# A change to a kernel

A Trainium2 kernel in Tile for eight cores. Each change is traced through the code before it is run; then its result is given, and at the end why.

## The inputs

From the reference program:

~~~python
D_MODEL = 1024
BATCH = 1
SEQ = 512
DEPTH = 1
N_META = 16
N_HEADS = 8
N_KV_HEADS = 2
HEAD_DIM = 128
Q_PER_KV = N_HEADS // N_KV_HEADS
ATTN_WIDTH = N_HEADS * HEAD_DIM
KV_WIDTH = N_KV_HEADS * HEAD_DIM
WINDOW = 128
BLOCK = 128
LRU_WIDTH = D_MODEL
LRU_BLOCKS = 8
LRU_BLOCK_DIM = LRU_WIDTH // LRU_BLOCKS
CONV_WIDTH = 4
LRU_C = 8.0
N_GROUPS = 4
EXPERTS_PER_GROUP = 4
N_EXPERTS = N_GROUPS * EXPERTS_PER_GROUP
TOP_K = 2
EXPERT_FF = 512
N_BRANCHES = 2
IN_WIDTH = ATTN_WIDTH + 2 * KV_WIDTH + 2 * LRU_WIDTH + N_BRANCHES * D_MODEL
IN_SPLITS = (ATTN_WIDTH, ATTN_WIDTH + KV_WIDTH, ATTN_WIDTH + 2 * KV_WIDTH,
             ATTN_WIDTH + 2 * KV_WIDTH + LRU_WIDTH, ATTN_WIDTH + 2 * KV_WIDTH + 2 * LRU_WIDTH)
EPS = 1e-6
NEG_INF = -1e30
kernel_name = 'hybrid_rglru_swa_hmoe_encoder_block'
~~~

The reference program's inputs, by name, type and shape, before any split over the cores:

~~~text
x: bfloat16 [1, 512, 1024]
meta_tokens: bfloat16 [16, 1024]
norm_mix_g: bfloat16 [1, 1024]
w_in: bfloat16 [1, 1024, 5632]
conv_w: bfloat16 [1, 4, 1024]
conv_b: bfloat16 [1, 1024]
lru_w_a: bfloat16 [1, 2, 8, 128, 128]
lru_b_a: bfloat16 [1, 2, 1024]
lru_w_x: bfloat16 [1, 2, 8, 128, 128]
lru_b_x: bfloat16 [1, 2, 1024]
lru_lambda: bfloat16 [1, 2, 1024]
attn_sink: bfloat16 [1, 8]
w_attn_branch: bfloat16 [1, 1024, 1024]
w_rec_branch: bfloat16 [1, 1024, 1024]
w_out: bfloat16 [1, 1024, 1024]
norm_ffn_g: bfloat16 [1, 1024]
w_group: bfloat16 [1, 1024, 4]
b_group: bfloat16 [1, 4]
w_router: bfloat16 [1, 1024, 16]
b_router: bfloat16 [1, 16]
moe_w_gate: bfloat16 [1, 16, 1024, 512]
moe_w_up: bfloat16 [1, 16, 1024, 512]
moe_w_down: bfloat16 [1, 16, 512, 1024]
final_norm_g: bfloat16 [1024]
~~~

## The kernel

This version passes the check below. Parts that the changes do not touch are left out, as marked.

~~~python
import numpy as np
from concourse import mybir
import concourse.bass as bass
from concourse.libnrt import PhysicalAddress
from concourse.replica_groups import get_dma_mask_from_physical, logical_to_physical_core_id
FP = mybir.dt.float32
BF = mybir.dt.bfloat16
AF = mybir.ActivationFunctionType
OP = mybir.AluOpType
AX = mybir.AxisListType
CORES = ("core_a", "core_b", "hbm")
NCORE = 8
D = 1024
KT = 8
T = 528
META = 16
REAL = 512
OWN = 64
EPS = 1e-6
NF = 12
def input_shard_spec():
    return {
        "conv_w": (None, None, CORES),
        "conv_b": (None, CORES),
        "lru_w_a": (None, None, CORES, None, None),
        "lru_w_x": (None, None, CORES, None, None),
        "lru_b_a": (None, None, CORES),
        "lru_b_x": (None, None, CORES),
        "lru_lambda": (None, None, CORES),
        "attn_sink": (None, CORES),
        "moe_w_gate": (None, CORES, None, None),
        "moe_w_up": (None, CORES, None, None),
        "moe_w_down": (None, CORES, None, None),
    }
def _const_table():
    p = np.arange(128)
    tri = (p[:, None] < p[None, :]).astype(np.float64)
    sel = (p[:, None] % 16 == np.arange(16)[None, :]).astype(np.float64)
    tab = np.concatenate([tri, sel], axis=1)
    import ml_dtypes
    return tab.astype(ml_dtypes.bfloat16)
def kernel(tc, ins, outs):
    nc = tc.nc
    out = outs[0]
    x, meta, w_in = ins["x"], ins["meta_tokens"], ins["w_in"]
    const_dram = nc.inline_tensor(_const_table(), name="consts")
    slope_dram = nc.inline_tensor(
        np.repeat(-np.exp2(-(np.arange(8, dtype=np.float32) + 1.0))[:, None], 128, axis=1).astype(np.float32),
        name="slopes")
    pid = nc.sync.partition_id()
    pid_v = nc.vector.partition_id()
    pid_p = nc.gpsimd.partition_id()
    with (
        tc.sbuf_pool(name="sb", bufs=1) as sb,
        tc.psum_pool(name="ps2", bufs=2) as ps2,
        tc.psum_pool(name="ps1", bufs=4) as ps1,
    ):
        def S(shape, dt, name, tag=None, bufs=None):
            if tag is None:
                return sb.tile(shape, dt, name=name)
            return sb.tile(shape, dt, name=name, tag=tag, bufs=bufs)
        def F(shape, dt, name):
            return S(shape, dt, name, tag="f", bufs=NF)
        def P1(shape, dt=FP):
            return ps1.tile(shape, dt, name="bank")
        def P2():
            return ps2.tile([128, 2, 512], FP, name="bank2")
        xb = S([128, 8, D], BF, "xb")
        dA, dB = xb[:, 0, :], xb[:, 1, :]
        dA = dA.rearrange("p (r c t) -> p r c t", r=8, c=2)
        dB = dB.rearrange("p (r c t) -> p r c t", r=8, c=2)
        dG = xb[:, 2:4, :].bitcast(FP).rearrange("p h (r c t) -> p (h r) c t", r=4, c=2)
        nall = xb[:, 4:8, :]
        gall = S([128, 4, 17], FP, "gall")
        wall = S([128, 4, 16], FP, "wall")
        cdk = S([128, 8, REAL], BF, "cdk")
        kvall = cdk[:]
        groups = [list(range(NCORE))]
        with tc.collective(
            replica_groups=groups, sems=13,
            shared_outs=[t[:] for t in (xb, gall, wall, cdk)],
        ) as cc:
            def send(dst, src, sem, **pattern):
                inc = cc.remote_dma_broadcast_einops(dst[:], src[:], remote_sem=sem, **pattern)
                cc.wait_inc(sem, inc, acquire=[dst[:]])
            TO_OWNER = "R (S b) a f -> S (R b) a f"
            def send_cols(dst, src, sem):
                send(dst.rearrange("p r c t -> p r (c t)"), src.rearrange("p r c t -> p r (c t)"), sem,
                     rearrange="R p S f -> S p R f")
            grp = pid // 4
            xall = S([128, 4, D], BF, "xall", "xx", 1)
            mt = S([META, D], BF, "meta", "f", NF)
            nc.scalar.dma_start(out=mt[:], in_=meta[:, :])
            vg = S([8, 128], BF, "vg")
            nc.scalar.dma_start(out=vg[:], in_=ins["norm_mix_g"][0, :].rearrange("(k p) -> k p", p=128))
            def xhalf(h):
                nc.sync.dma_start(out=xall[:, :, h * 512:(h + 1) * 512],
                                  in_=x[0, :, h * 512:(h + 1) * 512].rearrange("(i p) f -> p i f", p=128))
            xhalf(0)
            nslope = S([128, 1], FP, "nslope")
            nc.sync.dma_start(out=nslope[:], in_=slope_dram[bass.ds(pid, 1), :].rearrange("o p -> p o"))
            xhalf(1)
            xt = [xall[:, i, :] for i in range(4)]
            def wcols(name, col):
                t = S([128, KT, 128], BF, name, name, 1)
                nc.sync.dma_start(
                    out=t[:], in_=w_in[0, :, bass.ds(col, 128)].rearrange("(k p) n -> p k n", p=128))
                return t
            w_xr = wcols("w_xr", pid * 128 + 1536)
            mseg = S([128, 128], BF, "mseg")
            nc.sync.dma_start(out=mseg[:], in_=meta[:, :].rearrange("m (s f) -> (m s) f", f=128))
            w_k = wcols("w_k", grp * 128 + 1024)
            w_v = wcols("w_v", grp * 128 + 1280)
            lw = S([128, 4, 128], BF, "lw")
            for dr in range(2):
                nc.sync.dma_start(out=lw[:, 2 * dr, :], in_=ins["lru_w_a"][0, dr, 0, :, :])
                nc.sync.dma_start(out=lw[:, 2 * dr + 1, :], in_=ins["lru_w_x"][0, dr, 0, :, :])
            w_q = wcols("w_q", pid * 128)
            w_yr = wcols("w_yr", pid * 128 + 2560)
            w_g = S([128, KT, 2, 128], BF, "w_g")
            for c in range(2):
                nc.sync.dma_start(
                    out=w_g[:, :, c, :],
                    in_=w_in[0, :, bass.ds(pid * 128 + 3584 + 1024 * c, 128)].rearrange("(k p) n -> p k n", p=128))
            def wfull(name, src, after=None):
                t = S([128, KT, D], BF, name, "big", 3)
                if after is not None:
                    nc.vector.tensor_copy(t[0:1, 0, 0:1], after)
                nc.sync.dma_start(out=t[:], in_=src[0, :, :].rearrange("(k p) n -> p k n", p=128))
                return t
            vs = S([27, 128], BF, "vs")
            ct = S([128, 144], BF, "consts_sb")
            tri, sel = ct[:, 0:128], ct[:, 128:144]
            sinkb = S([128, 1], BF, "sinkb")
            wr = S([128, KT, 20], BF, "wr")
            bb = S([OWN, 20], BF, "bb")
            nc.sync.dma_start(out=ct[:], in_=const_dram[:, :])
            nc.sync.dma_start(out=wr[:, :, 0:4], in_=ins["w_group"][0, :, :].rearrange("(k p) n -> p k n", p=128))
            nc.sync.dma_start(out=wr[:, :, 4:20], in_=ins["w_router"][0, :, :].rearrange("(k p) n -> p k n", p=128))
            nc.sync.dma_start(out=bb[:, 0:4], in_=ins["b_group"][0:1, :].broadcast_to([OWN, 4]))
            nc.sync.dma_start(out=bb[:, 4:20], in_=ins["b_router"][0:1, :].broadcast_to([OWN, 16]))
            hres = S([OWN, D], BF, "hres")
            for a in range(4):
                nc.sync.dma_start(out=hres[16 * a:16 * a + 16, :], in_=x[0, bass.ds(pid * 16 + a * 128, 16), :])
            def wpart(t, src, ks, after=None):
                if after is not None:
                    nc.vector.tensor_copy(t[0:1, ks.start, 0:1], after)
                nc.sync.dma_start(out=t[:, ks, :], in_=src.rearrange("(k p) n -> p k n", p=128)[:, ks, :])
            Wr = S([128, KT, D], BF, "Wr", "big", 3)
            wpart(Wr, ins["w_rec_branch"][0, :, :], slice(0, 2))
            PE_, ACT_, DVE_, POOL_ = (mybir.EngineType.PE, mybir.EngineType.Activation, mybir.EngineType.DVE,
                                      mybir.EngineType.Pool)
            def warm(n, lhsT, rhs):
                pw = P1([128, 512])
                for _ in range(n):
                    nc.tensor.matmul(pw[:lhsT.shape[-1], :], lhsT, rhs, start=True, stop=True)
            def halves(ap):
                return ap.rearrange("p (j n) -> p j n", j=2)
            with tc.manual_schedule(engines={PE_, ACT_, DVE_, POOL_}):
                wide = S([128, 512], BF, "wide")
                nc.vector.memset(wide[:], 1.0)
                prime = S([128, 4], FP, "prime")
                nc.scalar.activation(prime[:, 0:1], wide[:, 0:1], AF.Square)
                identt = S([128, 128], BF, "ident")
                ident = identt[:]
                onesb = S([128, 128], BF, "onesb")
                nc.gpsimd.memset(onesb[:], 1.0)
                nc.gpsimd.affine_select(out=ident, in_=onesb[:], compare_op=OP.is_equal, fill=0.0,
                                        base=0, pattern=[[-1, 128]], channel_multiplier=1)
                ones = S([128, 128], FP, "ones")
                nc.gpsimd.memset(ones[:], 1.0)
                nhalf = S([128, 8], FP, "nhalf")
                nc.gpsimd.memset(nhalf[:], -0.5)
                epsb = S([128, 1], FP, "epsb")
                nc.gpsimd.memset(epsb[:], EPS)
                ss = S([128, 2, 8], FP, "ss")
                nc.gpsimd.memset(ss[:], 0.0)
                hot = S([10, 5, 128], BF, "hot")
                nc.gpsimd.memset(hot[:], 1.0)
                nc.gpsimd.affine_select(out=hot[:], in_=hot[:], compare_op=OP.is_ge, fill=0.0,
                                        base=0, pattern=[[-2, 5], [0, 128]], channel_multiplier=1)
                nc.gpsimd.affine_select(out=hot[:], in_=hot[:], compare_op=OP.is_ge, fill=0.0,
                                        base=1, pattern=[[2, 5], [0, 128]], channel_multiplier=-1)
                sel8 = S([128, META], FP, "sel8")
                nc.gpsimd.affine_select(out=sel8[:], in_=ones[:, 0:META], compare_op=OP.is_ge, fill=0.0,
                                        base=0, pattern=[[-8, META]], channel_multiplier=1)
                nc.gpsimd.affine_select(out=sel8[:], in_=sel8[:], compare_op=OP.is_ge, fill=0.0,
                                        base=7, pattern=[[8, META]], channel_multiplier=-1)
                idf = S([128, 128], FP, "idf")
                nc.gpsimd.tensor_copy(idf[:], ident)
                nc.gpsimd.dma_start(out=vs[0:4, :], in_=ins["conv_w"][0, :, :])
                nc.gpsimd.dma_start(out=vs[4:5, :], in_=ins["conv_b"][0:1, :])
                nc.gpsimd.dma_start(out=vs[5:7, :], in_=ins["lru_lambda"][0, :, :])
                nc.gpsimd.dma_start(out=vs[7:9, :], in_=ins["lru_b_a"][0, :, :])
                nc.gpsimd.dma_start(out=vs[9:11, :], in_=ins["lru_b_x"][0, :, :])
                nc.gpsimd.dma_start(out=vs[11:19, :], in_=ins["norm_ffn_g"][0, :].rearrange("(k p) -> k p", p=128))
                nc.gpsimd.dma_start(out=vs[19:27, :], in_=ins["final_norm_g"].rearrange("(k p) -> k p", p=128))
                nc.gpsimd.dma_start(out=sinkb[:], in_=ins["attn_sink"][0:1, 0:1].broadcast_to([128, 1]))
                xrp = S([128, T + 4], FP, "xrp")
                nc.gpsimd.memset(xrp[:, 0:2], 0.0)
                nc.gpsimd.memset(xrp[:, 2 + T:3 + T], 0.0)
                bi_i = F([128, 384], mybir.dt.int32, "bi_i")
                nc.gpsimd.iota(bi_i[:], pattern=[[-1, 384]], base=128, channel_multiplier=1)
                bias = S([128, 416], FP, "bias")
                nc.gpsimd.memset(bias[:, 0:16], 0.0)
                nc.gpsimd.memset(bias[:, 400:416], 0.0)
                bmid = bias[:, 16:400]
                nc.gpsimd.tensor_copy(bmid, bi_i[:])
                warm(6, wide[:, 0:128], wide[:])
                gT = S([128, KT], FP, "gT")
                pgv = P1([128, 128], BF)
                nc.tensor.transpose(pgv[:, 0:8], vg[:], ident[:8, :8])
                junk = F([128, D], BF, "junk")
                junk2 = F([128, D], BF, "junk2")
                msum = S([128, 1], FP, "msum")
                rinv = S([128, 8], FP, "rinv")
                sm = S([128, 27], FP, "sm")
                spt = S([128, 16], FP, "spt")
                g23 = sm[:, 11:27].rearrange("p (j k) -> p j k", j=2)
                lam = sm[:, 5:7]
                Rr = F([128, T], FP, "Rr")
                rinvT = S([10, 128], BF, "rinvT")
                rhl = S([128, 5, 2], BF, "rhl")
                nhl = S([128, 2, KT, T], BF, "nhl", "zz", 1)
                nh = [nhl[:, 0, k, :] for k in range(KT)]
                nl = [nhl[:, 1, k, :] for k in range(KT)]
                nown = S([128, 2, KT, 128 + META], BF, "nown", "nown", 1)
                j_p, j_v = pid_p % 4, pid_v % 4
                zx = P2()
                pr = P2()
                def half(i, h):
                    return xall[:, i, h * 512:(h + 1) * 512]
                def sq_act(i, h):
                    nc.scalar.activation(junk[:, 0:512], half(i, h), AF.Square, accum_out=ss[:, h, i:i + 1])
                def sq_dve(i, h):
                    nc.vector.scalar_tensor_tensor(junk2[:, 0:512], half(i, h), 1.0, half(i, h), op0=OP.mult, op1=OP.mult,
                                                   accum_out=ss[:, h, i:i + 1])
                pts = {}
                def trans(k):
                    pts[k] = P1([128, 512], BF)
                    for i in range(4):
                        nc.tensor.transpose(pts[k][:, i * 128:(i + 1) * 128], xt[i][:, k * 128:(k + 1) * 128], ident)
                def split(k):
                    split_h(k)
                    split_l(k)
                def split_h(k):
                    nc.scalar.activation(nh[k][:, META:T], pts[k][:], AF.Identity, scale=gT[:, k:k + 1])
                def split_l(k):
                    nc.vector.scalar_tensor_tensor(nl[k][:, META:T], pts[k][:], gT[:, k:k + 1], nh[k][:, META:T],
                                                   op0=OP.mult, op1=OP.subtract)
                def mm_x(k):
                    for src in (nh, nl):
                        for j in range(2):
                            nc.tensor.matmul(zx[:, j, 0:264], w_xr[:, k, :], src[k][:, j * 264:(j + 1) * 264],
                                             start=(k == 0 and src is nh), stop=(k == KT - 1 and src is nl))
                def own_copy(kk):
                    for c in range(2):
                        nc.gpsimd.tensor_copy(nown[:, c, kk, 0:128], nhl[:, c, kk, bass.ds(j_p * 128 + META, 128)])
                sq_dve(2, 0)
                nc.vector.tensor_copy(gT[:], pgv[:, 0:8])
                pmt = P1([128, KT, META], BF)
                for k in range(KT):
                    nc.tensor.transpose(pmt[:, k, :], mt[:, k * 128:(k + 1) * 128], ident[:META, :META])
                gm = S([128, KT, META], FP, "gm")
                nc.vector.tensor_tensor(gm[:], pmt[:], gT[:].rearrange("p (k o) -> p k o", o=1).broadcast_to([128, KT, META]),
                                        op=OP.mult)
                sq_act(0, 0)
                sq_dve(3, 0)
                trans(0)
                trans(1)
                trans(2)
                trans(3)
                split(0)
                split(1)
                nc.scalar.copy(nhl[:, 0, :, 0:META], gm[:])
                nc.vector.tensor_tensor(nhl[:, 1, :, 0:META], gm[:], nhl[:, 0, :, 0:META], op=OP.subtract)
                split(2)
                sq_act(1, 0)
                nc.scalar.activation(junk[:, 0:128], mseg[:], AF.Square, accum_out=msum[:])
                sq_dve(2, 1)
# ... lines 281 to 286 left out
                pms = P1([128, 128])
                nc.tensor.matmul(pms[:META, 0:1], sel8[:], msum[:], start=True, stop=True)
                nc.vector.tensor_copy(ss[:META, 0, 4:5], pms[:META, 0:1])
                nc.vector.tensor_scalar(rinv[:], ss[:, 0, :], 1.0 / D, EPS, op0=OP.mult, op1=OP.add)
# ... lines 291 to 316 left out
                for i in range(4):
                    nc.tensor.matmul(pr[:, 0, i * 128:(i + 1) * 128], hot[:, i, :], rinvT[:], start=True, stop=True)
                nc.tensor.matmul(pr[:, 1, 0:META], hot[:, 4, :], rinvT[:, 0:META], start=True, stop=True)
                nc.scalar.copy(Rr[:, META:T], pr[:, 0, :])
                nc.vector.tensor_copy(Rr[:, 0:META], pr[:, 1, 0:META])
# ... lines 322 to 337 left out
                for i in range(4):
                    st = S([128, 401], FP, f"st{i}", "st", 4)
                    W_ = (min(3, i + 1) - max(0, i - 1) + 1) * 128 + META
# ... lines 341 to 351 left out
                def kc(f):
                    for k in range(KT):
                        for c in range(2):
                            f(k, c, (k, c) == (0, 0), (k, c) == (KT - 1, 1))
# ... lines 356 to 362 left out
                def mm_q(ks):
                    for k in ks:
                        for src in (nh, nl):
                            nc.tensor.matmul(zq[:], w_q[:, k, :], src[k][:, META:T],
                                             start=(k == 0 and src is nh), stop=(k == KT - 1 and src is nl))
# ... lines 368 to 389 left out
                nc.vector.scalar_tensor_tensor(skv[:, 3, :], pv[:, 0:128], rj[:], skv[:, 2, :], op0=OP.mult, op1=OP.subtract)
                send(kvall.rearrange("p r (c n) -> p r c n", c=4), skv, cc.sems[7], repeat="R p c n -> S p R c n")
                wpart(Wr, ins["w_rec_branch"][0, :, :], slice(2, 4), skv[0:1, 3, 0:1])
                wpart(Wr, ins["w_rec_branch"][0, :, :], slice(4, 8), skv[0:1, 3, 0:1])
# ... lines 394 to 431 left out
                def mm_y(ks):
                    for k in ks:
                        for src in (nh, nl):
                            nc.tensor.matmul(zy[:], w_yr[:, k, :], src[k][:, META:T],
                                             start=(k == 0 and src is nh), stop=(k == KT - 1 and src is nl))
                mm_y(range(0, 6))
                pvm = ps2.tile([META, 2, 128], BF, name="bank2")
# ... lines 439 to 471 left out
                def by_owner(ap):
                    return ap.rearrange("p (a s b) -> p s a b", s=8, b=16)
                def owners(t, c, a0=0, a1=4):
                    return t[:, :, c, 16 * a0:16 * a1].rearrange("p s (a b) -> p s a b", b=16)
# ... lines 476 to 478 left out
                def scores(i):
# ... lines 480 to 492 left out
                    W_ = nk + META
# ... lines 494 to 502 left out
                def recip(i):
                    mx = pend[i][1]
                    nc.vector.reciprocal(mx[:, 3:4], mx[:, 2:3])
                def scale_p(i, st, mx, segs, b0, nb_):
                    W_ = nb_ * 128 + META
                    nc.scalar.activation(st[:, 0:W_], st[:, 0:W_], AF.Identity, scale=mx[:, 3:4])
                def probs(i, st, mx, segs, b0, nb_):
                    pT = P1([128, 4, 128])
                    Ph = S([128, 4, 128], BF, f"Ph{i}", "Ph", 2)
                    Pl = S([128, 4, 128], BF, f"Pl{i}", "Pl", 2)
                    for si, (so, sn) in enumerate(segs):
                        nc.tensor.transpose(pT[:sn, si, :], st[:, so:so + sn], idf[:])
                    nc.scalar.copy(Ph[:, 0:nb_, :], pT[:, 0:nb_, :])
                    nc.scalar.copy(Ph[:META, nb_, :], pT[:META, nb_, :])
                    nc.vector.tensor_tensor(Pl[:, 0:nb_, :], pT[:, 0:nb_, :], Ph[:, 0:nb_, :], op=OP.subtract)
                    nc.vector.tensor_tensor(Pl[:META, nb_, :], pT[:META, nb_, :], Ph[:META, nb_, :], op=OP.subtract)
                    return Ph, Pl
                def weigh(i, PP, st, mx, segs, b0, nb_):
                    if i % 2 == 0:
                        po_t[i // 2] = P1([128, 256])
                    po = po_t[i // 2][:, (i % 2) * 128:(i % 2) * 128 + 128]
                    nseg = len(segs)
                    full = [(n, si) for n in range(3) for si in range(nseg - 1)] + [(n, nseg - 1) for n in range(3)]
                    for n, si in full:
                        cp, cv = combos[n]
                        so, sn = segs[si]
                        vv = (vm[:, 0, :], vm[:, 1, :]) if si == nseg - 1 else (kv[:, b0 + si, 2, :], kv[:, b0 + si, 3, :])
                        nc.tensor.matmul(po, vv[cv], PP[cp][:sn, si, :], start=(n, si) == full[0], stop=(n, si) == full[-1])
                def attn_out(n):
                    src = by_owner(po_t[n][:])
                    h_, l_ = owners(sA, 0, 2 * n, 2 * n + 2), owners(sA, 1, 2 * n, 2 * n + 2)
                    nc.scalar.copy(h_, src)
                    nc.vector.tensor_tensor(l_, src, h_, op=OP.subtract)
                sG = S([128, 8, 2, 64], FP, "sG", "sg", 1)
                zg = []
                def gate(c, ks):
                    if not zg:
                        zg.append(P2())
                    for k in ks:
                        for src in (nh, nl):
                            nc.tensor.matmul(zg[0][:, c, :], w_g[:, k, c, :], src[k][:, META:T],
                                             start=(k == 0 and src is nh), stop=(k == KT - 1 and src is nl))
                zr = [F([128, REAL], FP, f"zr{c}") for c in range(2)]
                def gate_r(c):
                    nc.vector.tensor_tensor(zr[c][:], zg[0][:, c, :], Rr[:, META:T], op=OP.mult)
                def gate_act(c):
                    nc.scalar.activation(owners(sG, c), by_owner(zr[c][:]), AF.Tanh, scale=0.5)
# ... lines 550 to 564 left out
                def decay_in(dr, eng):
                    eng.tensor_tensor(tp_t[dr][:], tp_t[dr][:], ix_t[dr][:], op=OP.mult)
                def recur(dr):
                    a, u = a_t[dr], tp_t[dr]
                    h = F([128, T], FP, f"hd_scan{dr}")
                    if dr == 0:
                        nc.vector.tensor_tensor_scan(h[:], a[:], u[:], 0.0, op0=OP.mult, op1=OP.add)
                    else:
                        nc.vector.tensor_tensor_scan(h[:, ::-1], a[:, ::-1], u[:, ::-1], 0.0, op0=OP.mult, op1=OP.add)
                    hs.append(h)
# ... lines 575 to 605 left out
                nc.vector.tensor_tensor(owners(sB, 1), by_owner(rg[:]), owners(sB, 0), op=OP.subtract)
                send_cols(dB, sB[:], cc.sems[1])
                Wg = [S([128, KT, 512], BF, f"Wg{e}", tag, 1) for e, tag in ((0, "wg0"), (1, "xx"))]
                wpart(Wg[0], ins["moe_w_gate"][0, 0, :, :], slice(0, 4), sB[0:1, 7, 1, 0:1])
# ... lines 610 to 617 left out
                attn_out(1)
                send_cols(dA, sA[:], cc.sems[0])
                wpart(Wg[1], ins["moe_w_gate"][0, 1, :, :], slice(0, 4), sA[0:1, 7, 1, 63:64])
                gate_r(0)
# ... lines 622 to 624 left out
                nc.scalar.activation(prime[:, 2:3], sG[:, 0, 1, 0:1], AF.Sqrt, bias=epsb[:], scale=0.0)
                send_cols(dG, sG[:], cc.sems[2])
                wpart(Wg[1], ins["moe_w_gate"][0, 1, :, :], slice(4, 8), sG[0:1, 7, 1, 63:64])
            def moe(name, src, k, n, tag, bufs, after=None, eng=nc.vector):
                t = S([128, 2, k, n], BF, name, tag, bufs)
                for e in range(2):
                    if after is not None:
                        eng.tensor_copy(t[0:1, e, 0, 0:1], after)
                    nc.sync.dma_start(out=t[:, e, :, :], in_=src[0, e, :, :].rearrange("(k p) n -> p k n", p=128))
                return [t[:, 0, :, :], t[:, 1, :, :]]
            HV = (slice(0, 4), slice(4, 8))
            def mm64(pp, W, hl, ms, ks, fresh=True):
                for m in ms:
                    for k in ks:
                        for c in range(2):
                            nc.tensor.matmul(pp[m // 4][:, m % 4, :], W[:, k, m * 128:(m + 1) * 128], hl[:, k, c, :],
                                             start=fresh and m % 4 == 0 and k == 0 and c == 0,
                                             stop=m % 4 == 3 and k == KT - 1 and c == 1)
            def banks64():
                return [P1([128, 4, 64]), P1([128, 4, 64])]
            def gain(j, n=OWN):
                return g23[:, j, :].rearrange("p (k o) -> p k o", o=1).broadcast_to([128, KT, n])
            with tc.manual_schedule(engines={PE_, ACT_, DVE_, POOL_}):
# ... lines 648 to 658 left out
                for n, hv in enumerate(HV):
                    nc.tensor.matmul(pd[n], ident2[:], xTo[:, hv, :], start=True, stop=False)
                for n, hv in enumerate(HV):
                    nc.vector.scalar_tensor_tensor(m1[:, hv, :], dG[:, hv, 0, :], 1.0, pb[n][:], op0=OP.add, op1=OP.mult)
# ... lines 663 to 665 left out
                    if n == 0:
                        for m in range(8):
                            mm64(pd, Wo, mhl, (m,), range(0, 4), False)
                mm64(pd, Wo, mhl, range(0, 4), range(4, KT), False)
                mm64(pd, Wo, mhl, range(4, 8), range(4, KT), False)
                nc.gpsimd.memset(xb[0:OWN, 2:4, :], 0.0)
                u = F([128, 8, 64], FP, "un")
# ... lines 673 to 678 left out
                def hidden(n):
                    hv = HV[n]
                    nc.vector.tensor_tensor(u[:, hv, :], pd[n], ghalf[:, hv].rearrange(
                        "p (k o) -> p k o", o=1).broadcast_to([128, 4, OWN]), op=OP.mult)
                    nc.scalar.copy(uh[:, hv, :], u[:, hv, :])
                    nc.scalar.activation(sq2[:, hv, :], pd[n], AF.Square, scale=0.5)
                def sumsq(n):
                    for k in range(4 * n, 4 * n + 4):
                        nc.tensor.matmul(ppr[:OWN, 0:1], sq2[:, k, :], onesb[:, 0:1], start=k == 0, stop=k == KT - 1)
                def turn(n):
                    ptn = P1([128, 512], BF)
                    for k in range(4):
                        nc.tensor.transpose(ptn[:OWN, k * 128:(k + 1) * 128], uh[:, 4 * n + k, :], ident)
                    return ptn
                def logits(n):
                    for k in range(4 * n, 4 * n + 4):
                        for c in (uh, ul):
                            nc.tensor.matmul(plg[:OWN, 0:20], c[:, k, :], wr[:, k, :], start=k == 0 and c is uh,
                                             stop=k == KT - 1 and c is ul)
                def low(n):
                    nc.vector.tensor_tensor(ul[:, HV[n], :], u[:, HV[n], :], uh[:, HV[n], :], op=OP.subtract)
                incs = []
                def half(n):
                    ch = slice(n * 512, n * 512 + 512)
                    incs.append(cc.remote_dma_broadcast_einops(
                        nall[:, :, ch], nb[:, ch], remote_sem=cc.sems[3],
                        repeat="R (a b) f -> S (R b) a f", sizes=dict(a=4, b=16)))
                hidden(0)
                pt0 = turn(0)
# ... lines 708 to 722 left out
                half(1)
                cc.wait_inc(cc.sems[3], sum(incs), acquire=[nall])
                warm(8, uh[:, 7, :], Wg[1][:, 0, :])
                L_ = S([OWN, 20], FP, "L")
                nc.vector.scalar_tensor_tensor(L_[:], plg[:OWN, 0:20], r2, bb[:], op0=OP.mult, op1=OP.add)
                tk = S([OWN, 16], FP, "tk")
                BIG = 1e30
# ... lines 730 to 740 left out
                def low_of(n):
                    nc.vector.scalar_tensor_tensor(h1hl[:, 1, HV[n]], pd[n], 0.5, h1hl[:, 0, HV[n]],
                                                   op0=OP.mult, op1=OP.subtract)
# ... lines 744 to 747 left out
                top = S([OWN, 8], FP, "top")
                nc.vector.max(out=top[:], in_=E1f)
                nc.vector.tensor_scalar(sel1[:, 0:16], E1f, top[:, 1:2], 0.5, op0=OP.is_ge, op1=OP.mult)
                send(gall, sel1, cc.sems[4], repeat="R (a b) f -> S (R b) a f", sizes=dict(a=4, b=16))
                nc.vector.tensor_tensor(tk[:, 3:4], top[:, 0:1], top[:, 1:2], op=OP.subtract)
                nc.scalar.activation(tk[:, 4:5], tk[:, 3:4], AF.Tanh, scale=0.5)
                gA1 = S([OWN, 16], FP, "gA1")
                nc.vector.scalar_tensor_tensor(gA1[:], E1f, top[:, 0:1], sel1[:, 0:16], op0=OP.is_ge, op1=OP.subtract)
                low_of(0)
                low_of(1)
                warm(3, uh[:, 6, :], Wg[1][:, 0, :])
                pyT = {}
                TQ = (slice(0, 32), slice(32, 64))
                def base(q):
                    if q == 0:
                        pyT[q] = [P2(), P2()]
                        pyT["s"] = [pyT[q][0][:, 1, :], pyT[q][1][:, 1, :]]
                        pyT[q] = [t[:, 0, 0:128].rearrange("p (m c) -> p m c", m=4) for t in pyT[q]]
                    else:
                        pyT[q] = [P1([128, 4, 32])[:], P1([128, 4, 32])[:]]
                    for n, hv in enumerate(HV):
                        for c in range(2):
                            nc.tensor.matmul(pyT[q][n], ident, h1hl[:, c, hv, TQ[q]], start=c == 0, stop=False)
                msk = S([128, 4, 2], BF, "msk")
                nc.vector.tensor_scalar(msk[:], gall[:, :, bass.ds(pid_v * 2, 2)], 0.0, None, op0=OP.is_gt)
                far = S([128, 4, 2], FP, "far")
                nc.vector.tensor_scalar(far[:], gall[:, :, bass.ds(pid_v * 2, 2)], 0.0, 10000.0, op0=OP.is_le, op1=OP.mult)
                nc.vector.reciprocal(tk[:, 5:6], tk[:, 2:3])
                gts = S([OWN, 16], FP, "gts")
                nc.vector.scalar_tensor_tensor(gA1[:], gA1[:], tk[:, 4:5], sel1[:, 0:16], op0=OP.mult, op1=OP.add)
                nc.vector.tensor_scalar(gts[:], gA1[:], tk[:, 5:6], None, op0=OP.mult)
                send(wall, gts, cc.sems[12], repeat="R (a b) f -> S (R b) a f", sizes=dict(a=4, b=16))
                gh = S([128, 4, 2], FP, "gh")
                nc.gpsimd.tensor_scalar(gh[:], wall[:, :, bass.ds(pid_p * 2, 2)], 0.5, None, op0=OP.mult)
                ppos = P1([128, 4, 2])
                for a in range(4):
                    for b in range(a + 1):
                        nc.tensor.matmul(ppos[:, a, :], tri if b == a else onesb[:], msk[:, b, :], start=b == 0, stop=b == a)
                base(0)
                warm(1, uh[:, 5, :], Wg[1][:, 0, :])
                pos = S([128, 4, 2], FP, "pos")
                nc.vector.tensor_tensor(pos[:], far[:], ppos[:], op=OP.add)
                Wd = moe("Wd", ins["moe_w_down"], 4, D, "big", 3, pos[0:1, 0, 0:1], nc.gpsimd)
            cb = S([128, 4, D], BF, "cb", "big", 3)
            cmax = S([1, 1], mybir.dt.int32, "cmax")
            def count():
                mall = S([128, 4, 16], BF, "mall")
                nc.vector.tensor_scalar(mall[:], gall[:, :, 0:16], 0.0, None, op0=OP.is_gt)
                pcn = P1([128, 512])
                for a in range(4):
                    nc.tensor.matmul(pcn[0:1, 0:16], onesb[:, 0:1], mall[:, a, :], start=a == 0, stop=a == 3)
                nc.vector.tensor_reduce(cmax[:], pcn[0:1, 0:16], axis=AX.X, op=OP.max)
            def moe_pass(n):
                tg = f"_{n}"
                ps_ = pos
                if n:
                    ps_ = S([128, 4, 2], FP, "pos" + tg)
                    nc.vector.tensor_scalar(ps_[:], pos[:], -128.0 * n, None, op0=OP.add)
                Pm = F([128, 4, 2, 128], BF, "Pm" + tg)
                Pg = F([128, 4, 2, 128], BF, "Pg" + tg)
                for e in range(2):
                    for a in range(4):
                        nc.vector.tensor_scalar(Pm[:, a, e, :], iota[:], ps_[:, a, e:e + 1], gall[:, a, 16:17],
                                                op0=OP.is_equal, op1=OP.mult)
                for e in range(2):
                    for a in range(4):
                        nc.gpsimd.tensor_scalar(Pg[:, a, e, :], iota[:], ps_[:, a, e:e + 1], gh[:, a, e:e + 1],
                                                op0=OP.is_equal, op1=OP.mult)
                XT = S([128, 2, 8, 128], BF, "XT" + tg, "sg", 1)
                for e in range(2):
                    for j in range(2):
                        px = P1([128, 4, 128])
                        for a in range(4):
                            for jj in range(4):
                                dt_ = 4 * j + jj
                                nc.tensor.matmul(px[:, jj, :], nall[:, a, dt_ * 128:(dt_ + 1) * 128],
                                                 Pm[:, a, e, :], start=a == 0 and jj == 0, stop=a == 3 and jj == 3)
                        if j == 0:
                            nc.scalar.copy(XT[:, e, 0:4, :], px[:])
                        else:
                            nc.vector.tensor_copy(XT[:, e, 4:8, :], px[:])
                if n == 0:
                    count()
                hds = []
                for e in range(2):
                    pg, pu = P1([128, 4, 128]), P1([128, 4, 128])
                    for W, dst in ((Wg[e], pg), (Wu[e], pu)):
                        for m in range(4):
                            for k in range(KT):
                                nc.tensor.matmul(dst[:, m, :], W[:, k, m * 128:(m + 1) * 128],
                                                 XT[:, e, k, :], start=k == 0, stop=k == KT - 1)
                    hd = S([128, 4, 128], BF, f"hd{e}" + tg, f"hd{e}", 1)
                    th = F([128, 4, 128], FP, f"th{e}" + tg)
                    nc.scalar.activation(th[:], pg[:], AF.Tanh, scale=0.5)
                    nc.vector.scalar_tensor_tensor(th[:], th[:], 1.0, pg[:], op0=OP.add, op1=OP.mult)
                    nc.vector.tensor_tensor(hd[:], th[:], pu[:], op=OP.mult)
                    hds.append(hd)
                nc.scalar.activation(prime[:, 1:2], th[:, 0, 0:1], AF.Sqrt, bias=epsb[:], scale=0.0)
                if n == 0:
                    holder.append(nc.values_load(cmax[:], min_val=0, max_val=REAL))
                GT, Y = [], []
                for e in range(2):
                    ptg = P1([128, 4, 128], BF)
                    for a in range(4):
                        nc.tensor.transpose(ptg[:, a, :], Pg[:, a, e, :], ident)
                    gte = S([128, 4, 128], BF, f"GT{e}" + tg, f"GT{e}", 1)
                    nc.scalar.copy(gte[:], ptg[:])
                    GT.append(gte)
                for e in range(2):
                    ye = F([128, D], BF, f"Y{e}" + tg)
                    for h in range(2):
                        py = P1([128, 512])
                        for m in range(4):
                            nc.tensor.matmul(py[:], hds[e][:, m, :], Wd[e][:, m, h * 512:(h + 1) * 512],
                                             start=m == 0, stop=m == 3)
                        if h == 0:
                            nc.scalar.copy(ye[:, 0:512], py[:])
                        else:
                            nc.vector.tensor_copy(ye[:, 512:1024], py[:])
                    Y.append(ye)
                for a in range(4):
                    for h in range(2):
                        ch = slice(h * 512, h * 512 + 512)
                        pc = P1([128, 512])
                        for e in range(2):
                            nc.tensor.matmul(pc[:], GT[e][:, a, :], Y[e][:, ch], start=e == 0, stop=e == 1)
                        if n > 1:
                            nc.vector.tensor_tensor(cb[:, a, ch], cb[:, a, ch], pc[:], op=OP.add)
                        elif h == 1:
                            nc.scalar.copy(cb[:, a, ch], pc[:])
                        else:
                            nc.vector.tensor_copy(cb[:, a, ch], pc[:])
            of = [S([32, D], BF, f"of{q}", ("w_xr", "w_q")[q], 1) for q in range(2)]
            def exchange(dst, s):
                for q in range(2):
                    inc = 0
                    for a in (2 * q, 2 * q + 1):
                        inc += cc.remote_dma_broadcast_einops(dst[:, a:a + 1, :], cb[:, a:a + 1, :],
                                                              remote_sem=cc.sems[s + q], rearrange=TO_OWNER)
                    cc.wait_inc(cc.sems[s + q], inc, acquire=[dst[:, 2 * q:2 * q + 2, :]])
            def finish(parts, tg):
                v2 = S([128, 2, 8, 32], BF, "v2" + tg, "w_yr", 1)
                sq3 = F([128, 2, 8, 32], BF, "sq3" + tg)
                r3 = S([32, 2, 2], FP, "r3" + tg)
                pss, pf = {}, {}
                def total(q):
                    for m in range(8):
                        for a in range(2):
                            for n, cd in enumerate(parts):
                                nc.tensor.matmul(pyT[q][m // 4][:, m % 4, a * 16:(a + 1) * 16],
                                                 cd[:, 2 * q + a, m * 128:(m + 1) * 128], sel, start=False,
                                                 stop=m % 4 == 3 and a == 1 and n == len(parts) - 1)
                def squared(q, n):
                    nc.scalar.activation(sq3[:, q, HV[n]], pyT[q][n], AF.Square)
                def scaled(q, n):
                    nc.vector.tensor_tensor(v2[:, q, HV[n]], pyT[q][n], gain(1, 32)[:, HV[n], :], op=OP.mult)
                def rows(q):
                    pss[q] = pyT["s"][q]
                    for k in range(KT):
                        nc.tensor.matmul(pss[q][:32, 0:1], sq3[:, q, k, :], onesb[:, 0:1], start=k == 0, stop=k == KT - 1)
                    nc.scalar.activation(r3[:, q, 0:1], pss[q][:32, 0:1], AF.Sqrt, bias=epsb[:32, :], scale=1.0 / D)
                    nc.vector.reciprocal(r3[:, q, 1:2], r3[:, q, 0:1])
                def turned(q):
                    pf[q] = [P1([128, 384], BF), P1([128, 640], BF)]
                    for k in range(KT):
                        n, c = (0, k) if k < 3 else (1, k - 3)
                        nc.tensor.transpose(pf[q][n][:32, c * 128:(c + 1) * 128], v2[:, q, k, :], ident)
                def gather(q):
                    r = r3[:, q, 1:2]
                    nc.scalar.activation(of[q][:, 0:384], pf[q][0][:32, :], AF.Identity, scale=r)
                    nc.vector.tensor_scalar(of[q][:, 384:1024], pf[q][1][:32, :], r, None, op0=OP.mult)
                with tc.manual_schedule(engines={PE_, ACT_, DVE_, POOL_}):
                    total(0)
                    base(1)
                    for q in range(2):
                        if q:
                            total(q)
                        for n in range(2):
                            squared(q, n)
                            scaled(q, n)
                        rows(q)
                        turned(q)
                        gather(q)
            def to_root():
                for arm in tc.SwitchCoreId([POOL_]):
                    rank = arm.logical % NCORE
                    phys = [logical_to_physical_core_id(arm.logical - rank + r, arm.node_id_4) for r in range(NCORE)]
                    root = PhysicalAddress.from_phys(phys[0], node_id=arm.node_id_4)
                    masks = [get_dma_mask_from_physical(p, phys[0]) for p in phys]
                    for q in range(2):
                        part = xb[32 * q:32 * q + 32]
                        cc.remote_dma(part[:, rank, :], of[q][:], remote_sem=cc.sems[8 + q], pid=root.pnc,
                                      routing_id=root.rid, dma_engine_mask=masks[rank])
                    if rank == 0:
                        for q in range(2):
                            cc.wait_inc(cc.sems[8 + q], sum(m.bit_count() for m in masks), acquire=[xb[32 * q:32 * q + 32]])
            holder = []
            moe_pass(0)
            cd = cdk[:].rearrange("p (a c) n -> p a (c n)", c=2)
            exchange(cd, 5)
            with tc.If(holder[0] > 128, preferred_fallthrough_block=False, label="more") as more:
                for n in range(1, 4):
                    moe_pass(n)
                exchange(xb[:, 0:4, :], 10)
                finish([cd, xb[:, 0:4, :]], "_x")
                to_root()
            with more.Else():
                cc.rebase()
                finish([cd], "_0")
                to_root()
            for a in range(4):
                nc.sync.dma_start(
                    out=out[0, a * 128:(a + 1) * 128, :].rearrange("(s b) f -> b s f", s=8),
                    in_=xb[16 * a:16 * a + 16, :, :])
~~~

## The check

Each version is built for the chip and then run in the instruction-level simulator with its race detector on. The run must end, and the outputs must be finite and agree with the reference within bounds. A version can fail by a data race, a semaphore race, a deadlock, NaN or inf, wrong values, a read of memory that it has not written, or a refusal by the build. The simulator fills memory that was never written with NaN and refuses most reads of bytes that still belong to an earlier tile. Tile gives a tile its slot at its first write; tiles of one tag take their slots in the order in which the code first writes them, while other ready work may be reordered; a deadlock over slots is found when the kernel is built. The race detector takes semaphore waits and drains, with what follows from them, as order. Queue order serves between TensorE's matmuls and transposes, except in the row-tile case below; on another engine it does not order a compute instruction's write after an earlier compute instruction's read, whatever the distance. It also counts as data races, when nothing orders them, two engines on one PSUM bank and 32-partition quadrant, reads included; two matmuls from different row tiles of one tiling mode into one bank and quadrant; and two Pool instructions in which different Q7 cores both read or both write the same 16 partitions, the cores being counted from each operand's start partition. A wait on an engine's compute instruction covers its earlier compute instructions. Most reads of SBUF or PSUM bytes last written under another tensor's name are refused, padding included.

## Change 1, to the kernel above

~~~diff
--- before.py
+++ after.py
@@ -945,7 +945,7 @@
             moe_pass(0)
             cd = cdk[:].rearrange("p (a c) n -> p a (c n)", c=2)
             exchange(cd, 5)
-            with tc.If(holder[0] > 128, preferred_fallthrough_block=False, label="more") as more:
+            with tc.If(holder[0] > 0, preferred_fallthrough_block=False, label="more") as more:
                 for n in range(1, 4):
                     moe_pass(n)
                 exchange(xb[:, 0:4, :], 10)
~~~

### Trace

1. The diff has one hunk, in the condition of `tc.If`: `holder[0] > 128` becomes `holder[0] > 0`. No tile, tag, bank, semaphore, shape or index is rewritten. What changes is which already-built block runs: `moe_pass(1..3)`, `exchange(xb[:, 0:4, :], 10)`, `finish([cd, xb[:, 0:4, :]], "_x")` and `to_root()`, or the Else.

2. What is `holder[0]`? `count()` reduces with `OP.max` over 16 counts of chosen tokens into int32 `cmax`, and `values_load(cmax[:], min_val=0, max_val=REAL)` reads it. `sel1` marks two experts for each of 512 tokens, so the counts sum to at least 1024 and the maximum is at least 64. The condition is true on every run.

3. Can cores disagree about the branch? `mall` uses `gall[:, :, 0:16]`, which every core receives whole through `send(gall, ...)`. All eight therefore count the same numbers and enter the If. No rank waits on semaphores 10 or 11 for a peer that took the Else.

4. Are the values right with counts of 128 or less? An expert's positions are 0..127 for chosen tokens. Others get 10000 from `far` plus a count. In pass 1 `ps_ = pos - 128`: chosen tokens fall to -128..-1, others stay at 9872 or more. Pass 3 subtracts 384: at most -257, or at least 9616. Taking `iota` as a 0..127 row (its lines are left out), nothing matches, so `Pm` and `Pg` are zero.

5. Zero flows through finitely: `XT` = 0, `pg` = `pu` = 0, tanh(0) = 0, `th` = (0+1)*0 = 0, `hd` = 0, `Y` = 0, `pc` = 0. If some count exceeds 128, the same passes carry the remaining tokens and the original condition would have run them too.

6. Does `cb` keep pass 0's sums and count them twice? For n = 1, `if n > 1` is false, so `nc.scalar.copy` (h = 1) and `nc.vector.tensor_copy` (h = 0) overwrite all 4 x 1024 columns. Passes 2 and 3 add on top. Pass 0 was already sent to `cd`. Thus `cd` holds pass 0 and `xb[:, 0:4, :]` the rest, and `total` sums both through `parts`.

7. Does the overwrite of `cb` hit the first exchange's source? That send is a traced read of `cb[:, a:a+1, :]`, and the copies are traced writes of the same tile, so Tile supplies the wait, across the If as well.

8. Is all of `xb[:, 0:4, :]` written before `total` reads it? `exchange` loops q = 0, 1 with a in (0,1) and (2,3). `TO_OWNER` fills (R b) = 8*16 = 128 partitions. `wait_inc` on `cc.sems[10]` and `[11]` acquires columns 0:2 and 2:4. `sems=13` allows 0..12; 10 and 11 appear in no other printed line.

9. Do those sends land on bytes still in use? Columns 0..3 held `dA`, `dB` and `dG`. Their readers, such as the `m1` line on `dG`, and the memset of `xb[0:OWN, 2:4, :]` precede `moe_pass(0)`. A peer's exchange also needs this core's part of `gall`, sent later than hidden and its `m1` inputs. The remaining order is taken to be the collective's ready handling on the shared `xb`.

10. Could `to_root` overwrite root's `xb[0:64, 0:4, :]` while root's `total` still reads it? This access is specific to the branch. Peers have root's partials, but root's PE may still be reading. Ordering needs root's readiness, given after its traced reads. `cc.remote_dma` goes through the same `cc` object with `acquire=[xb[32 * q:32 * q + 32]]` on the root; the Else relies on the same mechanism for root's `nall` columns. The Trainium skill does not describe this handshake; no printed line bypasses it.

11. PSUM: `pyT[0]` holds both `bank2` slots, 4 banks. The passes use only `P1`, 4 banks rotated, each with its reader traced. `total` uses `start=False` onto `base`, its last stop at `n == len(parts) - 1`; for two parts that is n = 1. `base(1)` takes two `P1` slots and `turned` two more, as in the other arm.

12. Slots: each pass takes six "f" tiles of 12, plus "sg", `hd` and `GT` with one slot; every release follows its last reader within the pass. Both arms were already built, so neither space nor slot order moves with a compare constant. `> 0` is an ordinary register comparison.

13. Nothing found fails. The riskiest access is step 10's `to_root` write over columns root reads in `total`; the `acquire` on `xb` under the collective is the line it rests on. The forecast is a slower run with the same output, with some doubt left for a race in an arm that may not have run before.

Verdict before the run: it passes the check (chance of passing: 80 in 100).

### Result

The version failed with a data race.

~~~text
concourse.bass_interp.WorkerRaceCondition: Worker process crashed during simulation: 1 (exit code 1)
Worker 1 raised bass_rust.RaceCondition: Multi-core race on xb_109: prior op issued by core 0, current op issued by core 2 (detected on core 0)
WRITE(xb_109) without proper synchronization with prior op READ(xb_109) which is core 0 PE instruction #3454, but this WRITE is only synchronized with core 0 PE instructions through #3333.
Prior Instruction I-7261 :  PE Ldweights wait:S[DMAHOSTGEN0_88]>=80 in=[dt.bfloat16@xb_109_set+2048:[[8192, 128], [1, 128]]] tile_size=(128, 128) tile_position=(0, 0)  layer=timed_kernel
Current Instruction I-2795 :  PL RemoteDMAHostgenTriggerAnt wait:S[monotonic_255]>=R[Pool_monotonic_255_cnt] out=[dt.bfloat16@xb_109_set+2048:[[8192, 32], [1, 1024]]] in=[dt.bfloat16@of0_1385_set:[[1024, 32], [1, 1024]]] local_sem_update=SyncUpdate(sync_type='semaphore', id=135, ant_name='DMAHOSTGEN1_88', update_mode='sem-add-imm', update_value=16, update_reg=None) dma_engine_masks=[65535] alu_ops=[0] n_srcs=[1] n_dsts=[1] dst_core_ids=[4] dst_routing_ids=[0] dst_write_sems=[109] dst_write_sem_names=['collective_8_88'] src_core_ids=[256] src_read_sems=[256] src_read_sem_names=['']  layer=timed [cut]
Prior Instruction Traceback:
File "kernel.py", line 952, in kernel
finish([cd, xb[:, 0:4, :]], "_x")
File "kernel.py", line 924, in finish
total(q)
File "kernel.py", line 897, in total
nc.tensor.matmul(pyT[q][m // 4][:, m % 4, a * 16:(a + 1) * 16],
Current Instruction Traceback:
File "kernel.py", line 953, in kernel
to_root()
File "kernel.py", line 939, in to_root
cc.remote_dma(part[:, rank, 
~~~

## Trying a fix

The message names core 2's `to_root` write of `of0`, partitions 0 to 31, into core 0's `xb` at +2048, which is column 2. Core 0's PE #3454 reads that column through `xb[:, 0:4, :]` in `total`; the write is ordered only after PE #3333. The trace's step 10 named this access but trusted root's `wait_inc`. That call only makes root's later accesses wait for arrivals and tells no peer that root has finished reading. A peer enters `to_root` once its own `finish` is done, while root may still be in `total`. `holder[0] > 0` set it off by running this arm. The Else arm reads `cd` in `cdk`, which `to_root` never overwrites. A repair without a separate landing buffer has to carry root's last `total` read to every sender. A token after `finish` does so for both values of `q`; a separate landing buffer would cost 8 KiB per partition.

~~~diff
--- before.py
+++ after.py
@@ -78,5 +78,5 @@
         groups = [list(range(NCORE))]
         with tc.collective(
-            replica_groups=groups, sems=13,
+            replica_groups=groups, sems=14,
             shared_outs=[t[:] for t in (xb, gall, wall, cdk)],
         ) as cc:
@@ -951,4 +951,8 @@
                 exchange(xb[:, 0:4, :], 10)
                 finish([cd, xb[:, 0:4, :]], "_x")
+                nc.vector.tensor_copy(gts[0:32, :], of[1][:, 0:16])
+                inc = cc.remote_dma_broadcast_einops(wall[:], gts[:], remote_sem=cc.sems[13],
+                                                     repeat="R (a b) f -> S (R b) a f", sizes=dict(a=4, b=16))
+                cc.wait_inc(cc.sems[13], inc, acquire=[wall[:]], block_collective=True)
                 to_root()
             with more.Else():
~~~

`of[1]` follows the transposes of `turned(1)`, which follow `total(1)` on PE. The copy into `gts`, the broadcast and the blocking Pool wait therefore order every `to_root` write after root's reads. `wall` was last read for `gh`, before the partials that peers already received, so rewriting it should be safe. All cores take this arm, so the wait is met. New risks are the fourteenth semaphore, the blocking wait inside the arm, and a later fault hidden so far. Chance of passing: 77 in 100.

The patched version passed the check.

The pass confirms that the token closes the race on core 0's `xb` in this simulation; the patched version was not run on a chip. It cures the fault with some order to spare: every core waits for all eight tokens, though root's alone is needed. It gives up sending `of[0]` while the `q` = 1 half still runs. One phrase in the cause is too late: "once its own `finish` is done". A peer's first write needs only `of[0]`. "To every sender" is too wide: ranks 4 to 7 write columns 4 to 7 of root's `xb`, which root's `total` does not read, so only the peers of ranks 1 to 3 have to be held behind root's `total`.

## Why change 1 failed

The deciding rule is a settled fact: by default `wait_inc` orders its own core's later accesses to the acquired buffer and by itself holds no peer; with `block_collective=True`, as in the patch, it also holds that core's own later sends. Root's last message to its peers in the If arm was its `exchange` push, issued before its own `total`, so no arrival at a peer could order anything after that read. Before the change these lines were most likely protected by not running: the condition was `holder[0] > 128`.

On a chip harm is possible (not run): root's `total(1)` needs `cc.sems[11]` while core 2's `of[0]` needs only `cc.sems[10]`, so the write can replace unread partials. The Trainium skill's architecture overview calls unsynchronised concurrent access to the same memory a real hazard.

The trace in hindsight. Step 10 named the right buffer and pair, then closed it wrongly by assuming "root's readiness, given after its traced reads". Listing what root sends between `total` and `to_root` would have shown nothing at all.

Its claim that the Else arm relies on the same mechanism is also wrong. There `finish([cd], "_0")` reads `cdk`, and root's `nall` reads precede its `exchange(cd, 5)` push, whose arrival each peer's `total` needs. That push protects the Else arm.

Step 9 likewise left its remaining order to "ready handling" without a line. Step 13 repeated step 10's `acquire` as the closing line.

To carry over. When a condition change activates an arm that reads a shared buffer and then lets peers write it, find an order from the reader's last read of those bytes to each peer that writes them, such as a message sent after that read and waited for by those writers. The receiver's own `wait_inc` with `acquire=` is not one.
